# A change to a kernel

A Trainium2 kernel in Tile for eight cores. Each change is traced through the code before it is run; then its result is given, and at the end why.

## The inputs

From the reference program:

~~~python
D_MODEL = 1024
BATCH = 1
SEQ = 1024
DEPTH = 2
N_MIXERS = 2
D_TOK = 3 * D_MODEL // 4
D_MEM = D_MODEL - D_TOK
HG_EXPAND = 128
HG_HEADS = D_TOK // HG_EXPAND
HG_VDIM = D_TOK // HG_HEADS
HG_CHUNK = 64
GM_CHUNK = 128
GM_GROUPS = 6
GM_GDIM = D_TOK // GM_GROUPS
MEM_LEN = 256
MEM_HEADS = 4
MEM_HDIM = D_MEM // MEM_HEADS
D_FF = -(-8 * D_MODEL // (3 * 256)) * 256
N_A = (DEPTH + 1) // 2
N_B = DEPTH // 2
EPS = 1e-6
kernel_name = "hybrid_hgrn2_gmlp_memxattn"
_first_inputs = setup_float32
_narrow_inputs = setup_float32
~~~

The reference program's inputs, by name, type and shape, before any split over the cores:

~~~text
x: bfloat16 [1, 1024, 1024]
mem: bfloat16 [1, 256, 1024]
mix_norm: bfloat16 [2, 1024]
mem_norm: bfloat16 [2, 1024]
w_mem_kv: bfloat16 [2, 1024, 512]
w_out: bfloat16 [2, 1024, 1024]
hg_w_in: bfloat16 [1, 1024, 3328]
hg_lb: bfloat16 [3, 768]
hg_onorm: bfloat16 [1, 768]
gm_w_in: bfloat16 [1, 1024, 1792]
gm_ln_g: bfloat16 [1, 768]
gm_ln_b: bfloat16 [1, 768]
gm_ws: bfloat16 [1, 6, 128, 128]
gm_bs: bfloat16 [1, 6, 128]
ffn_norm: bfloat16 [2, 1024]
w_ffn_in: bfloat16 [2, 1024, 5632]
w_ffn_out: bfloat16 [2, 2816, 1024]
final_norm: bfloat16 [1024]
~~~

## The kernel

This version passes the check below. Parts that the changes do not touch are left out, as marked.

~~~python
import numpy as np
import concourse.bass as bass
import concourse.tile as tile
from concourse import mybir
from concourse.replica_groups import get_cc_xor_peer_info
from concourse.libnrt import logical_to_physical_core_id, PhysicalAddress, get_dma_mask_from_physical
BF = mybir.dt.bfloat16
F32 = mybir.dt.float32
H16 = mybir.dt.float16
U16 = mybir.dt.uint16
ACTF = mybir.ActivationFunctionType
ALU = mybir.AluOpType
AX = mybir.AxisListType
P = 128
D = 1024
KO = 8
NB = 2
T = 256
HPC = 3
DT = 384
FF = 2816
FH = 1408
NFT = 11
EPS = 1e-6
CHUNKS = [(0, 3), (3, 3), (6, 3), (9, 2)]
def input_shard_spec():
    return {
        "x": (None, ("core_a", "core_b"), None),
        "w_ffn_out": (None, "hbm", None),
    }
def _tables():
    tab = np.zeros((8, 20), np.float32)
    for r in range(8):
        j = r // 2
        for i in range(4):
            for m in range(4):
                tab[r, i * 4 + m] = 1.0 if i < m < j else 0.0
            tab[r, 16 + i] = 0.0 if i < j else -1.0e4
    cst = np.zeros((P, 128 + 32), np.float32)
    cst[:, 0:128] = np.eye(P)
    return tab, cst
def _peer(arm, rank):
    base = arm.logical - arm.logical % 8
    phys = logical_to_physical_core_id(base + rank, arm.node_id_4)
    pa = PhysicalAddress.from_phys(phys, node_id=arm.node_id_4)
    return dict(pid=pa.pnc, routing_id=pa.rid, dma_engine_mask=get_dma_mask_from_physical(arm.pa.phys, phys))
def kernel(tc, ins, outs):
    nc = tc.nc
    PSUM = bass.MemoryType.PSUM
    pools = [
        tc.tile_pool(name="cst", bufs=1),
        tc.tile_pool(name="wts", bufs=1),
        tc.tile_pool(name="act", bufs=1),
        tc.tile_pool(name="wrk", bufs=2),
        tc.tile_pool(name="ps", bufs=1, space=PSUM),
# ... lines 56 to 60 left out
def _body(tc, nc, ins, outs, cst, wts, act, wrk, ps):
    V, S, PE, G, SY = nc.vector, nc.scalar, nc.tensor, nc.gpsimd, nc.sync
    tab_np, _ = _tables()
    tab = nc.inline_tensor(tab_np, name="grp_tab")
    STW = 3 * 128 + 6
    st_s = act.tile([P, STW], BF, name="st_s")
    st_r = act.tile([P, 4, STW], BF, name="st_r")
    px = [act.tile([P, D], BF, name=f"px{b}") for b in range(NB)]
    rx = [[act.tile([P, D], BF, name=f"rx{e}{b}") for b in range(NB)] for e in range(2)]
    rx = rx + rx
    ls_s = [act.tile([P, 2], F32, name=f"ls_s{b}") for b in range(NB)]
    ls_r = [act.tile([P, 2], F32, name=f"ls_r{b}") for b in range(NB)]
    gat = [act.tile([P, 3, D], BF, name=f"gat{b}") for b in range(NB)]
    ones = cst.tile([P, 256], BF, name="ones")
    V.memset(ones[:], 1.0)
    ident32 = cst.tile([P, P], F32, name="ident32")
    V.memset(ident32[:], 0.0)
    tri = cst.tile([P, P], F32, name="tri")
    V.memset(tri[:], 1.0)
    rows = cst.tile([48, P], BF, name="rows")
    for n_, name in enumerate(("mix_norm", "ffn_norm", "mem_norm")):
        G.dma_start(out=rows[16 * n_:16 * n_ + 16, :], in_=ins[name][:, :].rearrange("l (k p) -> (l k) p", p=P))
    G.affine_select(out=ident32[:], in_=ident32[:], compare_op=ALU.not_equal, fill=1.0, base=0,
                    pattern=[[-1, P]], channel_multiplier=1)
    G.affine_select(out=tri[:], in_=tri[:], compare_op=ALU.is_ge, fill=0.0, base=0,
                    pattern=[[1, P]], channel_multiplier=-1)
    mhalf = cst.tile([P, 4], F32, name="mhalf")
# ... lines 88 to 90 left out
    ident = cst.tile([P, P], BF, name="ident")
    ident16 = cst.tile([P, P], H16, name="ident16")
# ... lines 93 to 98 left out
    with tc.collective(replica_groups=[list(range(8))], shared_outs=shared, sems=31) as cc:
        ET = mybir.EngineType
# ... lines 101 to 103 left out
def _main(tc, nc, ins, outs, cst, wts, act, wrk, ps, cc, tab, st_s, st_r, px, rx, ls_s, ls_r, gat, ident32, tri, ones, rows, ident, ident16, mhalf):
    V, S, PE, G, SY = nc.vector, nc.scalar, nc.tensor, nc.gpsimd, nc.sync
    POOL = mybir.EngineType.Pool
# ... lines 107 to 109 left out
    def bank(tag, dt=F32, name=None):
        n = 512 if dt == F32 else 1024
        return ps.tile([P, n], dt, tag=tag, bufs={"mm": 3, "acc": 3, "tr": 1, "wu": 1}[tag], name=name or tag)
    xb = [act.tile([P, D], BF, tag=f"xf{b}", name=f"xb{b}") for b in range(NB)]
    SY.dma_start(out=xb[0][:], in_=ins["x"][0, 0:P, :])
    S.dma_start(out=xb[1][:], in_=ins["x"][0, P:2 * P, :])
# ... lines 116 to 124 left out
    def wdma(out, in_):
        d = SY.dma_start(out=out, in_=in_)
        if held:
            tc.add_manual_dep(d.ins, held.pop().ins.name,
                              mybir.DependencyInfo(mybir.DependencyClass.Sync, mybir.DependencyReason.DATA), reason="states first")
        if len(dmas) >= 6:
            tc.add_manual_dep(d.ins, dmas[-6].ins.name,
                              mybir.DependencyInfo(mybir.DependencyClass.Sync, mybir.DependencyReason.DATA), reason="few in flight")
        dmas.append(d)
    def ko(ap):
        return ap.rearrange("(o p) n -> p o n", p=P)
    def slot(name):
        return wts.tile([P, KO * DT], BF, tag="wch", bufs=13, name=name)
    def cols_load(name, parts):
        t = slot(name)
        v = t[:].rearrange("p (o n) -> p o n", o=KO)
        for c, n, src in parts:
            m = 4 if n > P else 2
            for q in range(m):
                o = slice(q * KO // m, (q + 1) * KO // m)
                wdma(v[:, o, c:c + n], ko(src)[:, o, :])
        return v
    row4 = cst.tile([4, DT], BF, name="row4")
# ... lines 148 to 150 left out
    memb = [act.tile([P, D], BF, tag="xbn", bufs=2, name=f"memb{b}") for b in range(2)]
# ... lines 152 to 156 left out
    def load_wm(l):
        qsrc = [(0, P, w0[:, bass.ds(h128 + 3072, P)])] if l == 0 else []
        wm.append(cols_load(f"wm{l}", qsrc + [(P, P, ins["w_mem_kv"][l][:, bass.ds(h128, P)]),
                                       (2 * P, P, ins["w_mem_kv"][l][:, bass.ds(h128 + 256, P)])]))
    load_wm(0)
    wg = cols_load("wg", [(0, DT, w0[:, bass.ds(h384 + 2304, DT)])])
    tabt = cst.tile([P, 20], F32, name="tabt")
    SY.dma_start(out=tabt[:], in_=tab[bass.ds(pid, 1), :].broadcast_to([P, 20]))
    def rsqrt(out, in_, eps, scale=1.0):
        t = wrk.tile([P, 4], F32, tag="rsq", bufs=4, name="rsq")
        n = in_.shape[-1]
        V.tensor_scalar(t[:, 0:n], in_, scale, eps, ALU.mult, ALU.add)
        G.tensor_tensor(out, t[:, 0:n], mhalf[:, 0:n], ALU.pow)
    def n_sq(xt):
        ss = wrk.tile([P, 1], F32, tag="ss", bufs=3, name="ss")
        junk = wrk.tile([P, D], BF, tag="junk", bufs=1, name="junk")
        S.activation(junk[:], xt, ACTF.Square, accum_out=ss[:])
        return ss
    def n_rs(ss):
        r = wrk.tile([P, 1], F32, tag="rstd", bufs=4, name="rstd")
        rsqrt(r[:], ss[:], EPS, 1.0 / D)
        return r
    def n_xn(xt, r, out=None):
        xn = out if out is not None else wrk.tile([P, D], H16, tag="xn", bufs=2, name="xn")[:]
        V.tensor_scalar(xn, xt, r[:], None, ALU.mult)
        return xn
    def t_half(xn, half, tag="mm"):
        pt = bank(tag)
        for k in range(4):
            kk = half * 4 + k
            PE.matmul(pt[:, k * P:(k + 1) * P], lhsT=xn[:, kk * P:(kk + 1) * P], rhs=ident16[:], start=True, stop=True)
        return pt
    def t_evac(pt, half, g, out):
        V.tensor_tensor(out[:, half * 4:half * 4 + 4, :], pt[:].rearrange("p (k t) -> p k t", k=4),
                        g[:, half * 4:half * 4 + 4].unsqueeze(2).to_broadcast([P, 4, P]), ALU.mult)
    def norm_T(xn, g, out):
        for half in range(2):
            t_evac(t_half(xn, half), half, g, out)
    def hT_tile(b, name):
        return act.tile([P, KO, P], H16, tag=f"hT{b}", name=name)
    def mm_k(out, w, c0, n, rhs):
        for k in range(KO):
            PE.matmul(out, lhsT=w[:, k, c0:c0 + n], rhs=rhs[:, k, :], start=(k == 0), stop=(k == KO - 1))
    def send_pair(dst, src, sem, wait=2200):
        for arm in tc.SwitchCoreId([POOL], n=128):
            cc.remote_dma(dst, src, remote_sem=sem, **_peer(arm, (arm.logical % 8) ^ 1))
        cc.wait_inc(sem, 16, acquire=[dst], expected_ns=wait)
    wbank = bank("wu")
    def warm(n):
        for _ in range(n):
            PE.matmul(wbank[:, 0:256], lhsT=ones[:, 0:P], rhs=ones[:, 0:256], start=True, stop=True)
    warm(22)
    ss = [n_sq(xb[b][:]) for b in range(NB)]
    rA = n_rs(ss[0])
# ... lines 211 to 214 left out
    cols = cst.tile([P, 48], F32, name="cols")
# ... lines 216 to 228 left out
    c4 = cst.tile([P, 4, 3], F32, name="c4")
    V.tensor_copy(c4[:], r4[:, 0:12].rearrange("p (k d) -> p d k", d=4))
    hl = c4[:, 0:3, :]
    onrm = cst.tile([P, 3], F32, name="onrm")
    V.tensor_scalar(onrm[:], c4[:, 3, :], 0.5, None, ALU.mult)
    lbt = cst.tile([P, 6, 3], F32, name="lbt")
# ... lines 235 to 242 left out
    def proj_T(w, b):
        t = bank("acc")
        for i in range(HPC):
            mm_k(t[:, i * P:(i + 1) * P], w, i * P, P, hT[b])
        return t[:, 0:DT].rearrange("p (h t) -> p h t", h=HPC)
    mbig = cst.tile([P, 32], F32, name="mbig")
    mdia = cst.tile([P, 32], F32, name="mdia")
    s16 = cst.tile([P, 1], F32, name="s16")
    n16 = cst.tile([P, 1], F32, name="n16")
    mdu = cst.tile([P, 32], mybir.dt.int32, name="mdu")
# ... lines 253 to 260 left out
    scT = act.tile([P, NB, HPC, P], BF, name="scT")
    G.memset(scT[:].rearrange("p b h t -> p (b h t)").bitcast(F32), 0.0)
    kM = [act.tile([P, 2, 256], H16, name=f"kM{l}") for l in range(2)]
    for l in range(2):
        G.memset(kM[l][:].rearrange("p a b -> p (a b)").bitcast(F32), 0.0)
    def n_sq_v(xt):
        ss = wrk.tile([P, 1], F32, tag="ss", bufs=3, name="ssv")
        junk = wrk.tile([P, D], BF, tag="junk", bufs=1, name="junk")
        V.tensor_tensor_reduce(junk[:], xt, xt, 1.0, 0.0, ALU.mult, ALU.add, ss[:])
        return ss
    sg = act.tile([P, D], F32, tag="xr0", name="sg")[:, 0:768].rearrange("p (h t) -> p h t", h=HPC)
# ... lines 272 to 280 left out
    lb = cst.tile([P, 3, 3], F32, name="lb")
# ... lines 282 to 284 left out
    V.tensor_scalar(lb[:, 2, :], lbt[:, 5, :], -1.0, 1.0, ALU.mult, ALU.add)
    def mem_T_mm(k):
        pt = bank("mm")
        for u in range(2):
            for b in range(2):
                PE.matmul(pt[:, u * 256 + b * P:u * 256 + (b + 1) * P], lhsT=xm[b][:, (k + u) * P:(k + u + 1) * P], rhs=ident16[:], start=True, stop=True)
        return pt
    def mem_T_evac(l, mT, k, pt, dve=False):
        for u in range(2):
            if dve:
                V.tensor_scalar(mT[:, k + u, :], pt[:, u * 256:u * 256 + 256], gmem[l][:, k + u:k + u + 1], None, ALU.mult)
                continue
            S.activation(mT[:, k + u, :], pt[:, u * 256:u * 256 + 256], ACTF.Copy, scale=gmem[l][:, k + u:k + u + 1])
    mT0 = act.tile([P, KO, 256], H16, tag="m1", name="mT0")
    lf = [act.tile([P, DT], F32, tag=f"vg{i}", name=f"lf{i}")[:, 0:T] for i in range(2)]
    lf.append(wrk.tile([P, DT], F32, tag="sq", bufs=2, name="lf2")[:, 0:T])
    kT = act.tile([P, HPC, T], BF, tag="kT", name="kT")
    bb = act.tile([P, D], F32, tag="xr1", name="bb")[:, 0:768].rearrange("p (h t) -> p h t", h=HPC)
# ... lines 303 to 307 left out
    xmt = act.tile([P, 2, D], H16, tag="m0", name="xm")
    xm = [xmt[:, b, :] for b in range(2)]
    vt = act.tile([P, NB, DT], BF, name="vt")
    def tok_proj(out, w, hTb):
        for k in range(KO):
            PE.matmul(out, lhsT=hTb[:, k, :], rhs=w[:, k, :], start=(k == 0), stop=(k == KO - 1))
# ... lines 314 to 316 left out
    qT = act.tile([P, HPC, T], BF, name="qT")
    pqs = [proj_T(wq, b) for b in range(2)]
    ek = act.tile([P, HPC, T], BF, tag="x32", name="ek")
    kst = act.tile([P, HPC, T], BF, tag="x16", name="kst")
    def e_kst(i):
        V.tensor_tensor(kst[:, i, :], ek[:, i, :], kT[:, i, :], ALU.mult)
    kps = [bank("mm", BF), bank("tr", BF)]
    ktk = act.tile([P, HPC, NB, P], BF, tag="kb", name="ktk")
    def state_T(i):
        t, o = kps[i // 2], (i % 2) * 256
        for b in range(NB):
            PE.transpose(t[:, o + b * P:o + (b + 1) * P], kst[:, i, b * P:(b + 1) * P], ident[:])
    for i in range(HPC):
        for b in range(NB):
            c = slice(b * P, (b + 1) * P)
            V.tensor_tensor_scan(bb[:, i, c], ones[:, 0:P], lf[i][:, c], 0.0, ALU.mult, ALU.add)
        b2 = bb[:, i, :].rearrange("p (n t) -> p n t", t=P)
        V.tensor_tensor(lf[i].rearrange("p (n t) -> p n t", t=P), b2[:, :, P - 1:P].to_broadcast([P, 2, P]), b2, ALU.subtract)
        if i < 2:
            S.activation(vt[:, i, :], pvs[i][:, 0:DT], ACTF.Copy)
        S.activation(ek[:, i, :], lf[i], ACTF.Exp)
        if i:
            e_kst(i - 1)
            state_T(i - 1)
        if i == 1:
            S.activation(qT[:, :, 0:P], pqs[0], ACTF.Copy)
    dec = act.tile([P, HPC, NB], F32, name="dec")
    blast = bb[:].rearrange("p h (b t) -> p h b t", b=NB)[:, :, :, P - 1]
    ltot = act.tile([P, HPC], F32, name="ltot")
    V.tensor_scalar(xm[0], memb[0][:], rm[0][:], None, ALU.mult)
    e_kst(2)
    S.activation(dec[:], blast, ACTF.Exp)
    S.activation(qT[:, :, P:2 * P], pqs[1], ACTF.Copy)
    V.tensor_copy(ktk[:, 0:2].rearrange("p h b k -> p (h b k)"), kps[0][:, 0:512])
    state_T(2)
    def blk(t, b, u):
        return t[:, :, b * P:(b + 1) * P].rearrange("p h (n two u) -> p h n two u", two=2, u=u)
    def blk1(t, u):
        return t[:, :, :].rearrange("p h (n two u) -> p h n two u", two=2, u=u)
    def lvl_sub(hh, b):
        n = 64 // hh
        d = wrk.tile([P, HPC, P], F32, tag="dd", bufs=6, name=f"d{hh}")
        bv, dv = blk(bb, b, hh), blk1(d, hh)
        ref = bv[:, :, :, 0, hh - 1:hh].to_broadcast([P, HPC, n, hh])
        G.tensor_tensor(dv[:, :, :, 0, :], ref, bv[:, :, :, 0, :], ALU.subtract)
        G.tensor_tensor(dv[:, :, :, 1, :], bv[:, :, :, 1, :], ref, ALU.subtract)
        return d
    def mid_sub(b):
        d = wrk.tile([P, HPC, P], F32, tag="dd", bufs=6, name="db")
        b48 = bb[:, :, b * P:(b + 1) * P].rearrange("p h (n t) -> p h n t", t=16)
        G.tensor_tensor(d[:].rearrange("p h (n t) -> p h n t", t=16), b48, b48[:, :, :, 7:8].to_broadcast([P, HPC, 8, 16]), ALU.subtract)
        return d
    def lvl_exp(d, scale=1.0, e=None):
        e = wrk.tile([P, HPC, P], BF, tag="ee", bufs=4, name="e") if e is None else e
        S.activation(e[:], d, ACTF.Exp, scale=scale)
        return e
    xs = {hh: act.tile([P, HPC, T], BF, tag=f"x{hh}", name=f"x{hh}") for hh in (64, 32)}
    def lvl_mul(hh, b, e):
        ev, ov, kv, qv_ = blk1(e, hh), blk(xs[hh], b, hh), blk(kT, b, hh), blk(qT, b, hh)
        V.tensor_tensor(ov[:, :, :, 0, :], ev[:, :, :, 0, :], kv[:, :, :, 0, :], ALU.mult)
        V.tensor_tensor(ov[:, :, :, 1, :], ev[:, :, :, 1, :], qv_[:, :, :, 1, :], ALU.mult)
# ... lines 378 to 382 left out
    SA = act.tile([P, HPC, P], BF, name="SA")
    Sps = [bank("acc") for _ in range(3)]
    def state_mm(i, b):
        o = Sps[b][:, i * P:(i + 1) * P] if i < 2 else Sps[2][:, b * P:(b + 1) * P]
        PE.matmul(o, lhsT=ktk[:, i, b, :], rhs=vt[:, b, i * P:(i + 1) * P], start=True, stop=True)
        return o
    so = {(i, b): state_mm(i, b) for b in range(NB) for i in range(2)}
    for b in range(NB):
        so[2, b] = state_mm(2, b)
    pq = bank("tr")
    mm_k(pq[:, 0:P], wm[0], 0, P, hT[0])
    mm_k(pq[:, P:2 * P], wm[0], 0, P, hT[1])
    e64 = lvl_exp(d64[:])
    S.activation(SA[:, 0:2, :], Sps[0][:, 0:256].rearrange("p (h v) -> p h v", h=2), ACTF.Copy)
    S.activation(SA[:, 2, :], Sps[2][:, 0:P], ACTF.Copy)
    for i in range(HPC):
        st_last = V.scalar_tensor_tensor(st_s[:, i * P:(i + 1) * P], SA[:, i, :], dec[:, i, 1:2], so[i, 1], ALU.mult, ALU.add)
    V.tensor_scalar(xm[1], memb[1][:], rm[1][:], None, ALU.mult)
    d32 = lvl_sub(32, 0)
    db = mid_sub(0)
    d16 = lvl_sub(16, 0)
    for arm in tc.SwitchCoreId([POOL], n=128):
        r = arm.logical % 8
        for xr_ in (2, 4, 6):
            cc.remote_dma(st_r[:, r // 2, :], st_s[:], remote_sem=sem_st, **_peer(arm, r ^ xr_))
        tot = sum(bin(_peer(arm, r ^ xr_)["dma_engine_mask"]).count("1") for xr_ in (2, 4, 6))
        assert tot == 32, tot
    cc.wait_inc(sem_st, 32, acquire=[st_r[:]])
    eB = []
    for u in range(2):
        t = act.tile([P, D], BF, tag="xbn", bufs=2, name=f"eB{u}")
        eB += [t[:, v * DT:(v + 1) * DT].rearrange("p (h t) -> p h t", h=HPC) for v in range(2)]
    xs[16] = act.tile([P, HPC, T], BF, tag="x16", name="x16")
    qb = act.tile([P, HPC, T], BF, tag="vg0", name="qb")
    kb = act.tile([P, HPC, T], BF, tag="kb", name="kb")
    qst = act.tile([P, HPC, T], BF, tag="vg1", name="qst")
    qm0 = act.tile([P, T], H16, name="qm0")
    bs = [slice(b * P, (b + 1) * P) for b in range(NB)]
    vM = []
    def mem_k_mm(l, mT):
        pk = bank("mm")
        mm_k(pk[:, 0:256], wm[l], P, P, mT)
        return pk
    def mem_v_mm(l, mT, pk):
        for mt in range(2):
            for k in range(KO):
                PE.matmul(pk[:, 256 + mt * P:256 + (mt + 1) * P], lhsT=mT[:, k, mt * P:(mt + 1) * P], rhs=wm[l][:, k, 256:384],
                          start=(k == 0), stop=(k == KO - 1))
    def mem_kv_evac(l, pk):
        kk = kM[l]
        vv = act.tile([P, 2, P], H16, name=f"vM{l}")
        for hh in range(2):
            S.activation(kk[64 * hh:64 * hh + 64, hh, :], pk[64 * hh:64 * hh + 64, 0:256], ACTF.Copy)
        S.activation(vv[:], pk[:, 256:512].rearrange("p (a d) -> p a d", a=2), ACTF.Copy)
        vM.append(vv)
    ldt = act.tile([P, 4, HPC], F32, name="ldt")
    wl = act.tile([P, 2, 3, HPC], F32, name="wl")
    tmp = wrk.tile([P, 3, HPC, 4], F32, tag="wltmp", bufs=1, name="wltmp")
    def weights():
        V.tensor_tensor(ldt[:], st_r[:, :, 384:387], st_r[:, :, 387:390], ALU.add)
        V.tensor_tensor(tmp[:], ldt[:].rearrange("p m h -> p h m").unsqueeze(1).to_broadcast([P, 3, 3, 4]),
                        tabt[:, 0:12].rearrange("p (i m) -> p i m", i=3).unsqueeze(2).to_broadcast([P, 3, 3, 4]), ALU.mult)
        V.tensor_reduce(wl[:, 0], tmp[:], axis=AX.X, op=ALU.add)
        V.tensor_tensor(wl[:, 0], wl[:, 0], tabt[:, 16:19].unsqueeze(2).to_broadcast([P, 3, 3]), ALU.add)
        S.activation(wl[:, 0], wl[:, 0], ACTF.Exp)
        V.tensor_tensor(wl[:, 1], wl[:, 0], dec[:, :, 0].unsqueeze(1).to_broadcast([P, 3, 3]), ALU.mult)
    sw = act.tile([P, NB, 3, HPC, P], BF, name="sw")
    def weigh(b):
        for eng, s0, s1 in (((V, 0, 1), (G, 2, 3), (V, 1, 2)) if b == 0 else ((G, 0, 3),)):
            eng.tensor_tensor(sw[:, b, s0:s1], st_r[:, s0:s1, 0:DT].rearrange("p s (h v) -> p s h v", h=HPC),
                              wl[:, b, s0:s1].unsqueeze(3).to_broadcast([P, s1 - s0, HPC, P]), ALU.mult)
    def scores_mm(b):
        x64, x32, x16 = xs[64], xs[32], xs[16]
        pa = bank("acc")
        pbc = bank("acc" if b else "mm")
        t0 = b * P
        for i in range(HPC):
            c = i * P
            PE.matmul(pa[0:64, c + 64:c + 128], lhsT=x64[:, i, t0:t0 + 64], rhs=x64[:, i, t0 + 64:t0 + 128], start=True, stop=True)
        for i in range(HPC):
            c = i * P
            for u in range(2):
                o = 64 * u
                PE.matmul(pa[o:o + 32, c + o + 32:c + o + 64], lhsT=x32[:, i, t0 + o:t0 + o + 32],
                          rhs=x32[:, i, t0 + o + 32:t0 + o + 64], start=True, stop=True)
        for i in range(HPC):
            for u in range(4):
                o = 32 * u
                PE.matmul(pbc[o:o + 32, i * 32:i * 32 + 32], lhsT=x16[:, i, t0 + o:t0 + o + 32],
                          rhs=x16[:, i, t0 + o:t0 + o + 32], start=True, stop=True, tile_position=(0, o))
        for i in range(HPC):
            for u in range(4):
                o = 32 * u
                PE.matmul(pbc[o:o + 32, 128 + i * 32:128 + i * 32 + 32], lhsT=kb[:, i, t0 + o:t0 + o + 32],
                          rhs=qb[:, i, t0 + o:t0 + o + 32], start=True, stop=True, tile_position=(0, o))
        return pa, pbc
    def scores_evac(b, pa, pbc):
        pa3 = pa[:, 0:384].rearrange("p (h t) -> p h t", h=3)
        dd = wrk.tile([P, HPC, 32], F32, tag="dcomp", bufs=2, name="dcomp")
        V.tensor_tensor(dd[:], pbc[:, 0:96].rearrange("p (h t) -> p h t", h=3), mbig[:].unsqueeze(1).to_broadcast([P, 3, 32]), ALU.mult)
        V.copy_predicated(dd[:], mdu[:].unsqueeze(1).to_broadcast([P, 3, 32]), pbc[:, 128:224].rearrange("p (h t) -> p h t", h=3))
        for u in range(4):
            o = 32 * u
            if u % 2:
                S.activation(scT[o:o + 32, b, :, o:o + 32], dd[o:o + 32, :, :], ACTF.Copy)
            else:
                G.tensor_copy(scT[o:o + 32, b, :, o:o + 32], dd[o:o + 32, :, :])
        S.activation(scT[0:64, b, :, 64:128], pa3[0:64, :, 64:128], ACTF.Copy)
        V.tensor_copy(scT[0:32, b, :, 32:64], pa3[0:32, :, 32:64])
        V.tensor_copy(scT[64:96, b, :, 96:128], pa3[64:96, :, 96:128])
    def attn_mm(l, qmb, tag="acc"):
        pscore = bank(tag)
        PE.matmul(pscore[:], lhsT=qmb, rhs=kM[l][:].rearrange("p h m -> p (h m)"), start=True, stop=True)
        return pscore[:].rearrange("p (h m) -> p h m", h=2)
    def attn_max(s3):
        nm = wrk.tile([P, 4], F32, tag="nm", bufs=2, name="nm")
        V.tensor_reduce(nm[:, 0:2], s3, axis=AX.X, op=ALU.max)
        V.tensor_scalar(nm[:, 0:2], nm[:, 0:2], -0.125, None, ALU.mult)
        return nm
    def attn_exp(s3, nm):
        pr = wrk.tile([P, 2, 256], H16, tag="pr", bufs=2, name="pr")
        for hh in range(2):
            S.activation(pr[:, hh, :], s3[:, hh, :], ACTF.Exp, scale=0.125, bias=nm[:, hh:hh + 1], accum_out=nm[:, 2 + hh:3 + hh])
        return pr
    def attn_div(nm, pr):
        V.reciprocal(nm[:, 2:4], nm[:, 2:4])
        for hh in range(2):
            V.tensor_scalar(pr[:, hh, :], pr[:, hh, :], nm[:, 2 + hh:3 + hh], None, ALU.mult)
    def attn_T(pr):
        pT = bank("tr", H16)
        for hh in range(2):
            for mt in range(2):
                PE.transpose(pT[:, (hh * 2 + mt) * P:(hh * 2 + mt + 1) * P], pr[:, hh, mt * P:(mt + 1) * P], ident16[:])
        return pT
    def attn_Tc(pT):
        prT = wrk.tile([P, 4, P], H16, tag="prT", bufs=2, name="prT")
        V.tensor_copy(prT[:].rearrange("p a t -> p (a t)"), pT[:, 0:512])
        return prT
    def attn_o(l, prT, out):
        po = bank("mm")
        for hh in range(2):
            for mt in range(2):
                PE.matmul(po[64 * hh:64 * hh + 64, 0:P], lhsT=vM[l][:, mt, 64 * hh:64 * hh + 64], rhs=prT[:, hh * 2 + mt, :],
                          start=(mt == 0), stop=(mt == 1))
        S.activation(out, po[:, 0:P], ACTF.Copy)
    hd = [act.tile([P, 4, P], BF, tag=f"hd{b}", name=f"hd0{b}") for b in range(NB)]
    gts = [act.tile([P, DT], BF, tag=f"uT{b}", name=f"gate{b}") for b in range(NB)]
    def g_proj(b):
        pg = bank("acc")
        tok_proj(pg[:, 0:DT], wg, hT[b])
        return pg
    gth = {}
    def g_tanh(b, pg):
        gth[b] = wrk.tile([P, DT], F32, tag="sq", bufs=2, name="gth")
        S.activation(gth[b][:], pg[:, 0:DT], ACTF.Tanh, scale=0.5)
    def g_mul(b, pg):
        V.scalar_tensor_tensor(gts[b][:], gth[b][:], 1.0, pg[:, 0:DT], ALU.add, ALU.mult)
    def hg_mm(b):
        po = bank("acc")
        for i in range(HPC):
            o = po[:, i * P:(i + 1) * P]
            c = slice(i * P, (i + 1) * P)
            PE.matmul(o, lhsT=scT[:, b, i, :], rhs=vt[:, b, c], start=True, stop=False)
            if b:
                PE.matmul(o, lhsT=qst[:, i, P:2 * P], rhs=SA[:, i, :], start=False, stop=False)
            for s_ in range(3):
                PE.matmul(o, lhsT=qst[:, i, b * P:(b + 1) * P], rhs=sw[:, b, s_, i, :], start=False, stop=(s_ == 2))
        return po
    def hg_norm(b, po):
        sq = wrk.tile([P, DT], F32, tag="sq", bufs=2, name="sq")
        S.activation(sq[:], po[:, 0:DT], ACTF.Square)
        ss = wrk.tile([P, 3], F32, tag="ss3", bufs=2, name="ss3")
        V.tensor_reduce(ss[:], sq[:].rearrange("p (h v) -> p h v", h=3), axis=AX.X, op=ALU.add)
        r3 = wrk.tile([P, 3], F32, tag="r3", bufs=2, name="r3")
        rsqrt(r3[:], ss[:], EPS, 1.0 / P)
        return r3
    def hg_gate(b, po, r3):
        og = wrk.tile([P, DT], BF, tag="og", bufs=2, name="og")
        for i in range(HPC):
            c = slice(i * P, (i + 1) * P)
            V.scalar_tensor_tensor(og[:, c], po[:, c], r3[:, i:i + 1], gts[b][:, c], ALU.mult, ALU.mult)
        return og
    def hg_outT(b, og):
        pT = bank("tr", BF)
        for i in range(HPC):
            PE.transpose(pT[:, i * P:(i + 1) * P], og[:, i * P:(i + 1) * P], ident[:])
        V.tensor_tensor(hd[b][:, 0:3, :], pT[:, 0:384].rearrange("p (h t) -> p h t", h=3),
                        onrm[:].unsqueeze(2).to_broadcast([P, 3, P]), ALU.mult)
    held.append(st_last)
    load_wm(1)
    def load_wo(l):
        w = slot(f"wo{l}")
        v = w[:].rearrange("p (k n) -> p k n", k=3)
        m = wts.tile([P, D], BF, tag="wom", bufs=2, name=f"wom{l}")
        src = ins["w_out"][l, bass.ds(h384, DT), :].rearrange("(k p) n -> p k n", p=P)
        for k in range(3):
            wdma(v[:, k, :], src[:, k, :])
        wdma(m[:], ins["w_out"][l, bass.ds(h128 + 768, P), :])
        return lambda k, c: v[:, k, c] if k < 3 else m[:, c]
    def load_ffi(l):
        r = []
        for (c0, n) in CHUNKS:
            r.append([cols_load(f"ffi{l}{c0}{gu}", [(0, n * P, ins["w_ffn_in"][l][:, bass.ds(h1408 + (gu * FF + c0 * P), n * P)])])
                      for gu in range(2)])
        return r
    def load_ffo(l):
        r = []
        for (c0, n) in CHUNKS:
            v = slot(f"ffo{l}{c0}")[:].rearrange("p (k n) -> p k n", k=3)
            for k in range(n):
                wdma(v[:, k, :], ins["w_ffn_out"][l, (c0 + k) * P:(c0 + k + 1) * P, :])
            r.append(v)
        return r
    wo0 = load_wo(0)
    lng = cst.tile([P, 2, DT], BF, name="lng")
    SY.dma_start(out=lng[:, 0, :], in_=ins["gm_ln_g"][0:1, bass.ds(h384, DT)].broadcast_to([P, DT]))
    SY.dma_start(out=lng[:, 1, :], in_=ins["gm_ln_b"][0:1, bass.ds(h384, DT)].broadcast_to([P, DT]))
    h3 = SY.snap(h * 3)
    wsr = cst.tile([P, HPC, P], BF, name="wsr")
    SY.dma_start(out=wsr[:], in_=ins["gm_ws"][0, bass.ds(h3, 3), :, :].rearrange("g t s -> t g s"))
    bsr = cst.tile([1, DT], BF, name="bsr")
    SY.dma_start(out=bsr[:], in_=ins["gm_bs"][0:1, bass.ds(h3, 3), :].rearrange("o g t -> o (g t)"))
    gfin = cst.tile([P, D], BF, name="gfin")
    SY.dma_start(out=gfin[:], in_=ins["final_norm"][0:D].unsqueeze(0).broadcast_to([P, D]))
    ffi0 = load_ffi(0)
    ffo0 = load_ffo(0)
    wv1 = cols_load("wv1", [(0, DT, w1[:, bass.ds(h384 + 768, DT)])])
    wqm1 = wts.tile([P, KO, P], BF, tag="wom", bufs=2, name="wqm1")
    wdma(wqm1[:], ko(w1[:, bass.ds(h128 + 1536, P)]))
    wu1 = cols_load("wu1", [(0, DT, w1[:, bass.ds(h384, DT)])])
    wo1 = load_wo(1)
    ffi1 = load_ffi(1)
    ffo1 = load_ffo(1)
    pms = {k: mem_T_mm(k) for k in (0, 2, 4)}
    pg0 = g_proj(0)
    e32 = lvl_exp(d32[:])
    S.preload_act_table_set("exp_and_others")
    V.tensor_scalar(db[:], db[:], 80.0, -80.0, ALU.min, ALU.max)
    lvl_mul(64, 0, e64)
    e1 = lvl_exp(db[:])
    lvl_mul(32, 0, e32)
    e16 = lvl_exp(d16[:])
    V.tensor_tensor(qb[:, :, bs[0]], e1[:], qT[:, :, bs[0]], ALU.mult)
    e2 = lvl_exp(db[:], -1.0)
    lvl_mul(16, 0, e16)
    mem_T_evac(0, mT0, 0, pms[0])
    mem_T_evac(0, mT0, 2, pms[2], True)
    V.tensor_tensor(kb[:, :, bs[0]], e2[:], kT[:, :, bs[0]], ALU.mult)
    mem_T_evac(0, mT0, 4, pms[4])
    mem_T_evac(0, mT0, 6, mem_T_mm(6), True)
    eq = lvl_exp(bb[:, :, bs[0]])
    S.activation(qm0[:], pq[:, 0:256], ACTF.Copy)
    d64 = lvl_sub(64, 1)
    d32 = lvl_sub(32, 1)
    db1 = mid_sub(1)
    d16 = lvl_sub(16, 1)
    pa0, pbc0 = scores_mm(0)
    pk0 = mem_k_mm(0, mT0)
    mem_v_mm(0, mT0, pk0)
    V.tensor_tensor(qst[:, :, bs[0]], eq[:], qT[:, :, bs[0]], ALU.mult)
    scores_evac(0, pa0, pbc0)
    g_tanh(0, pg0)
    mem_kv_evac(0, pk0)
    sA = attn_mm(0, qm0[:, bs[0]], "mm")
    warm(4)
    weights()
    nmA = attn_max(sA)
    weigh(0)
    g_mul(0, pg0)
    prA = attn_exp(sA, nmA)
    po0 = hg_mm(0)
    mT1 = act.tile([P, KO, 256], H16, tag="m1", name="mT1")
    pms = {k: mem_T_mm(k) for k in (0, 2)}
    r30 = hg_norm(0, po0)
    attn_div(nmA, prA)
    mem_T_evac(1, mT1, 0, pms[0])
    mem_T_evac(1, mT1, 2, pms[2])
    pT = attn_T(prA)
    og0 = hg_gate(0, po0, r30)
    prT = attn_Tc(pT)
    pms = {k: mem_T_mm(k) for k in (4, 6)}
    mem_T_evac(1, mT1, 4, pms[4])
    warm(3)
    mem_T_evac(1, mT1, 6, pms[6])
    hg_outT(0, og0)
    attn_o(0, prT, hd[0][:, 3, :])
    pk1 = mem_k_mm(1, mT1)
    xr = [act.tile([P, D], F32, tag=f"xr{b}", name=f"xr{b}") for b in range(NB)]
    HS = [slice(0, 512), slice(512, 768), slice(768, 1024)]
    XS = [slice(0, 512), slice(512, 1024)]
    def send_parts(e, b, parts):
        for arm in tc.SwitchCoreId([POOL], n=128):
            to = _peer(arm, (arm.logical % 8) ^ 1)
            for p in parts:
                cc.remote_dma(rx[e][b][:, HS[p]], px[b][:, HS[p]], remote_sem=sem_x[e][b][p], **to)
        for p in parts:
            cc.wait_inc(sem_x[e][b][p], 16, acquire=[rx[e][b][:, HS[p]]], expected_ns=2200)
    fins = {}
    def fin1(b, half):
        if half == 0:
            fins[b] = wrk.tile([P, 3], F32, tag="ss2", bufs=3, name="ssf")
        V.tensor_tensor(xr[b][:, HS[half]], xr[b][:, HS[half]], rx[3][b][:, HS[half]], ALU.add)
        sq_half(xr[b], half, fins[b])
    def reduce_pair(e, b, mms, res_in):
        last = e == 3 and b == 1
        for p, sl_ in enumerate(HS):
            acc = bank("acc")
            a_ = acc[:, 0:sl_.stop - sl_.start]
            mms(a_, p)
            S.activation(px[b][:, sl_], a_, ACTF.Copy)
            V.tensor_tensor(xr[b][:, sl_], res_in[:, sl_], a_, ALU.add)
            if (p, last) == (1, True):
                send_parts(e, b, (0, 1))
                fin1(b, 0)
        send_parts(e, b, (2,) if last else (0, 1, 2))
    def out_proj(e, b, w, hdb, res):
        def mms(acc, p):
            for k in range(4):
                PE.matmul(acc, lhsT=hdb[:, k, :], rhs=w(k, HS[p]),
                          start=(k == 0), stop=(k == 3))
        reduce_pair(e, b, mms, res)
    hTn, ab = {}, {}
    def sq_half(xt, half, ss):
        junk = wrk.tile([P, D], BF, tag="junk", bufs=1, name="junk")
        S.activation(junk[:, HS[half]], xt[:, HS[half]], ACTF.Square, accum_out=ss[:, half:half + 1])
    def rs_halves(ss):
        t = wrk.tile([P, 4], F32, tag="rsq", bufs=4, name="rsq")
        r = wrk.tile([P, 1], F32, tag="rstd", bufs=4, name="rstd")
        V.tensor_scalar(t[:, 0:1], ss[:, 0:1], 1.0 / D, EPS, ALU.mult, ALU.add)
        V.tensor_scalar(t[:, 1:2], ss[:, 1:2], 1.0 / D, t[:, 0:1], ALU.mult, ALU.add)
        V.tensor_scalar(t[:, 2:3], ss[:, 2:3], 1.0 / D, t[:, 1:2], ALU.mult, ALU.add)
        G.tensor_tensor(r[:], t[:, 2:3], mhalf[:, 0:1], ALU.pow)
        return r
    def ab1(e, b, half):
        if half == 0:
            ab[b] = (act.tile([P, D], BF, tag="xbn", bufs=2, name=f"xn{e}{b}"), wrk.tile([P, 3], F32, tag="ss2", bufs=3, name="ss2"), e)
        t, ss, _ = ab[b]
        V.tensor_tensor(t[:, HS[half]], xr[b][:, HS[half]], rx[e][b][:, HS[half]], ALU.add)
        sq_half(t, half, ss)
    def ab2(b):
        t, ss, e = ab[b]
        ab[b] = (t, rs_halves(ss))
    def ab5(e, b):
        G.tensor_tensor(xr[b][:], xr[b][:], rx[e][b][:], ALU.add)
    def ab3(b):
        t, r = ab[b]
        xn = wrk.tile([P, D], H16, tag="xn", bufs=2, name="xn")
        for sl_ in XS:
            V.tensor_scalar(xn[:, sl_], t[:, sl_], r[:], None, ALU.mult)
        ab[b] = xn[:]
    def ab4(b, g, tag="acc"):
        hTn[b] = hT_tile(b, "hn")
        p0, p1 = t_half(ab[b], 0, tag), t_half(ab[b], 1, tag)
        t_evac(p0, 0, g, hTn[b])
        for k in range(4, 8):
            S.activation(hTn[b][:, k, :], p1[:, (k - 4) * P:(k - 3) * P], ACTF.Copy, scale=g[:, k:k + 1])
    def hooks(e, b, g, ks=(0, 1, 2, 4)):
        return {("i", ks[0]): [lambda: ab1(e, b, 0), lambda: ab1(e, b, 1)], ("i", ks[1]): [lambda: ab1(e, b, 2), lambda: ab2(b)],
                ("i", ks[2]): [lambda: ab3(b), lambda: ab5(e, b)], ("i", ks[3]): [lambda: ab4(b, g)]}
    def ffn_in(l, b, hTb, ffi, hk={}, tanh=False):
        aT = act.tile([P, 16, P], BF, tag=f"m{b}", name=f"aT{l}{b}")
        tiles = [(ci, c0, j) for ci, (c0, n) in enumerate(CHUNKS) for j in range(n)]
        pts = {}
        def evac(p):
# ... lines 747 to 749 left out
            aTv = aT[:, 2 * p:2 * p + n, :].rearrange("p u t -> p (u t)")
            sgt = wrk.tile([P, 256], F32, tag="sgt", bufs=2, name="sgt")
            if tanh:
                S.activation(sgt[:, 0:n * P], gate, ACTF.Tanh, scale=0.5)
                V.scalar_tensor_tensor(sgt[:, 0:n * P], sgt[:, 0:n * P], 1.0, gate, ALU.add, ALU.mult)
                V.scalar_tensor_tensor(aTv, sgt[:, 0:n * P], 0.5, up, ALU.mult, ALU.mult)
            else:
                S.activation(sgt[:, 0:n * P], gate, ACTF.Silu)
                V.tensor_tensor(aTv, sgt[:, 0:n * P], up, ALU.mult)
        early = (2,) if tanh else ()
        for c, (ci, c0, j) in enumerate(tiles):
            p, u = c // 2, c % 2
            if u == 0:
                pts[p] = bank("mm")
            for gu in range(2):
                mm_k(pts[p][:, gu * 256 + u * P:gu * 256 + (u + 1) * P], ffi[ci][gu], j * P, P, hTb)
            last = u == 1 or c == NFT - 1
            if last and p in early:
                evac(p)
            for f in hk.get(("i", c), ()):
                f()
            if last and p not in early:
                evac(p)
        return aT
    def ffn_out(l, e, b, aT, ffo, hk={}):
        for f in hk.get(("o", 0, -1), ()):
            f()
        def mms(acc, p):
            for ci, (c0, n) in enumerate(CHUNKS):
                for j in range(n):
                    c = c0 + j
                    PE.matmul(acc, lhsT=aT[:, c, :], rhs=ffo[ci][:, j, HS[p]],
                              start=(c == 0), stop=(c == NFT - 1))
                    for f in hk.get(("o", p, c), ()):
                        f()
        reduce_pair(e, b, mms, xr[b])
    out_proj(0, 0, wo0, hd[0], xb[0])
    weigh(1)
    mem_v_mm(1, mT1, pk1)
    for p in range(3):
        ab1(0, 0, p)
    ab2(0)
    ab3(0)
    warm(20)
    ab4(0, gffn[0])
    mem_kv_evac(1, pk1)
    hB = {}
    wsT = cst.tile([P, HPC, P], BF, name="wsT")
    def b_0():
        ab5(0, 0)
        V.tensor_scalar(db1[:], db1[:], 80.0, -80.0, ALU.min, ALU.max)
        hB["s"] = attn_mm(0, qm0[:, bs[1]])
        hB["pg"] = g_proj(1)
        hB["e64"], hB["e32"] = lvl_exp(d64[:]), lvl_exp(d32[:])
        lvl_exp(db1[:], e=eB[1])
        hB["nm"] = attn_max(hB["s"])
        lvl_mul(64, 1, hB["e64"])
        lvl_mul(32, 1, hB["e32"])
    def b_1():
        lvl_exp(d16[:], e=eB[0])
        lvl_exp(db1[:], -1.0, e=eB[2])
        hB["pr"] = attn_exp(hB["s"], hB["nm"])
        g_tanh(1, hB["pg"])
        lvl_exp(bb[:, :, bs[1]], e=eB[3])
        lvl_mul(16, 1, eB[0])
        V.tensor_tensor(qb[:, :, bs[1]], eB[1], qT[:, :, bs[1]], ALU.mult)
        V.tensor_tensor(kb[:, :, bs[1]], eB[2], kT[:, :, bs[1]], ALU.mult)
    def b_2():
        attn_div(hB["nm"], hB["pr"])
        g_mul(1, hB["pg"])
        V.tensor_tensor(qst[:, :, bs[1]], eB[3], qT[:, :, bs[1]], ALU.mult)
    def b_3():
        hB["sc"] = scores_mm(1)
        hB["prT"] = attn_Tc(attn_T(hB["pr"]))
        scores_evac(1, *hB["sc"])
    def b_4():
        attn_o(0, hB["prT"], hd[1][:, 3, :])
        wsp = bank("tr", BF)
        for g in range(HPC):
            PE.transpose(wsp[:, g * P:(g + 1) * P], wsr[:, g, :], ident[:])
        V.tensor_tensor(wsT[:], wsp[:, 0:384].rearrange("p (g t) -> p g t", g=3), tri[:].unsqueeze(1).to_broadcast([P, 3, P]), ALU.mult)
    def b_5():
        hB["po"] = hg_mm(1)
        hB["r3"] = hg_norm(1, hB["po"])
    def b_6():
        hB["og"] = hg_gate(1, hB["po"], hB["r3"])
    def b_7():
        hg_outT(1, hB["og"])
    hd1 = [act.tile([P, 4, P], BF, tag=f"hd{b}", name=f"hd1{b}") for b in range(NB)]
    vg, uT, qm1, pvv, puu, at = {}, {}, {}, {}, {}, {}
    def mix_v_mm(b):
        pv = bank("acc")
        tok_proj(pv[:, 0:DT], wv1, hTn[b])
        pvv[b] = pv
    def mix_v(b):
        pv = pvv[b]
        vg[b] = act.tile([P, DT], F32, tag=f"vg{b}", name=f"vg{b}")
        S.activation(vg[b][:], pv[:, 0:DT], ACTF.Gelu)
        st6 = wrk.tile([P, 6], F32, tag="st6", bufs=2, name="st6")
        V.bn_stats(st6[:], vg[b][:])
        V.bn_aggr(ls_s[b][:], st6[:])
        send_pair(ls_r[b][:], ls_s[b][:], sem_ls[b], None)
    def mix_q(b):
        pq_ = bank("tr")
        mm_k(pq_[:, 0:P], wqm1, 0, P, hTn[b])
        qm1[b] = act.tile([P, P], H16, name=f"qm1{b}")
        V.tensor_copy(qm1[b][:], pq_[:, 0:P])
    def mix_u_mm(b):
        pu = bank("acc")
        for i in range(HPC):
            mm_k(pu[:, i * P:(i + 1) * P], wu1, i * P, P, hTn[b])
        puu[b] = pu
    def mix_u(b):
        pu = puu[b]
        uT[b] = act.tile([P, HPC, P], BF, tag=f"uT{b}", name=f"uT{b}")
        S.activation(uT[b][:], pu[:, 0:384].rearrange("p (h t) -> p h t", h=3), ACTF.Gelu)
    def mix_ln1(b):
        sm = wrk.tile([P, 4], F32, tag="sm", bufs=2, name="sm")
        V.tensor_tensor(sm[:, 0:2], ls_s[b][:], ls_r[b][:], ALU.add)
        V.tensor_tensor(sm[:, 2:3], ls_s[b][:, 0:1], ls_r[b][:, 0:1], ALU.subtract)
        V.tensor_scalar(sm[:, 0:2], sm[:, 0:2], 0.5, None, ALU.mult)
        V.tensor_tensor(sm[:, 3:4], sm[:, 2:3], sm[:, 2:3], ALU.mult)
        V.scalar_tensor_tensor(sm[:, 1:2], sm[:, 3:4], 0.25, sm[:, 1:2], ALU.mult, ALU.add)
        rsqrt(sm[:, 3:4], sm[:, 1:2], EPS)
        vc = wrk.tile([P, DT], F32, tag="sq", bufs=2, name="vc")
        V.scalar_tensor_tensor(vc[:], vg[b][:], sm[:, 0:1], lng[:, 0, :], ALU.subtract, ALU.mult)
        return sm, vc
    def mix_ln2(b, sm, vc):
        vn = wrk.tile([P, DT], BF, tag="og", bufs=2, name="vn")
        V.scalar_tensor_tensor(vn[:], vc[:], sm[:, 3:4], lng[:, 1, :], ALU.mult, ALU.add)
        return vn
    def mix_sp(b, vn):
        psv = bank("mm")
        for g in range(HPC):
            o = psv[:, g * P:(g + 1) * P]
            PE.matmul(o, lhsT=vn[:, g * P:(g + 1) * P], rhs=wsT[:, g, :], start=True, stop=False)
            PE.matmul(o, lhsT=ones[0:1, 0:P], rhs=bsr[:, g * P:(g + 1) * P], start=False, stop=True)
        V.tensor_tensor(hd1[b][:, 0:3, :], uT[b][:], psv[:, 0:384].rearrange("p (g t) -> p g t", g=3), ALU.mult)
    def at_max(b):
        at[b] = [at[b], attn_max(at[b])]
    def at_exp(b):
        at[b] = [at[b][1], attn_exp(*at[b])]
    def at_T(b):
        at[b] = attn_Tc(attn_T(at[b][1]))
    def table(name):
        return lambda: S.preload_act_table_set(name)
    def m1_in(b):
        mix_v_mm(b)
        mix_v(b)
        mix_q(b)
        mix_u_mm(b)
        mix_u(b)
        S.preload_act_table_set("exp_and_others")
        at[b] = attn_mm(1, qm1[b][:])
    def m1_ln1(b):
        vn[b] = mix_ln1(b)
    def m1_ln2(b):
        vn[b] = mix_ln2(b, *vn[b])
    def m1_ao(b):
        attn_o(1, at[b], hd1[b][:, 3, :])
        mix_sp(b, vn[b])
    def m1_hooks(b, g):
        return {
# ... lines 913 to 920 left out
            ("o", 1, 4): [do(ab3, b)],
            ("o", 2, 4): [do(ab4, b, g, "mm")],
        }
    vn = {}
    def merge(*ds):
        r = {}
        for d in ds:
            for k, v in d.items():
                r.setdefault(k, []).extend(v)
        return r
    def do(f, *a):
        return lambda: f(*a)
    hk = {("i", 0): [b_0], ("i", 1): [b_1], ("i", 2): [b_2, b_3], ("i", 3): [b_4], ("i", 4): [b_5], ("i", 6): [b_6], ("i", 7): [b_7]}
    hk.update({
        ("i", 8): [do(out_proj, 0, 1, wo0, hd[1], xb[1])],
        ("o", 0, 0): [do(ab1, 0, 1, 0), do(ab1, 0, 1, 1)],
        ("o", 0, 2): [do(ab1, 0, 1, 2), do(ab2, 1)],
        ("o", 0, 9): [do(ab3, 1)],
        ("o", 1, 6): [do(ab4, 1, gffn[0], "mm")],
    })
    aT = ffn_in(0, 0, hTn[0], ffi0, hk, True)
    S.preload_act_table_set("gelu_and_others")
    ffn_out(0, 1, 0, aT, ffo0, hk)
    ab5(0, 1)
    hk = merge(hooks(1, 0, gmix[1]), m1_hooks(0, gffn[1]))
    aT = ffn_in(0, 1, hTn[1], ffi0, hk, True)
    ffn_out(0, 1, 1, aT, ffo0, hk)
    S.preload_act_table_set("gelu_and_others")
    ab5(2, 0)
    hk = merge(hooks(1, 1, gmix[1]), m1_hooks(1, gffn[1]))
    aT = ffn_in(1, 0, hTn[0], ffi1, hk, True)
    ffn_out(1, 3, 0, aT, ffo1, hk)
    S.preload_act_table_set("silu_and_others")
    def fin2(b):
        rs = rs_halves(fins[b])
        fin = act.tile([P, D], BF, tag=f"xf{b}", name=f"fin{b}")
        for half, sl_ in enumerate(XS):
            V.scalar_tensor_tensor(fin[:, sl_], xr[b][:, sl_], rs[:], gfin[:, sl_], ALU.mult, ALU.mult)
        for arm in tc.SwitchCoreId([POOL], n=128):
            r = arm.logical % 8
            for half, sl_ in enumerate(XS):
                if r >= 2 and r % 2 == b:
                    cc.remote_dma(gat[b][:, r // 2 - 1, sl_], fin[:, sl_], remote_sem=sem_g[b][half], **_peer(arm, 0))
                elif r == 0:
                    base = arm.logical
                    tot = 0
                    for q in range(2 + b, 8, 2):
                        sp = logical_to_physical_core_id(base + q, arm.node_id_4)
                        tot += bin(get_dma_mask_from_physical(sp, arm.pa.phys)).count("1")
                    cc.wait_inc(sem_g[b][half], tot, acquire=[gat[b][:, :, sl_]])
        o = outs[0][0].rearrange("(j b p) n -> b p j n", b=2, p=P)[b]
        SY.dma_start(out=o[:, 0, :], in_=fin[:])
        for half, sl_ in enumerate(XS):
            (SY if half else S).dma_start(out=o[:, 1:4, sl_], in_=gat[b][:, :, sl_])
    ab5(2, 1)
    aT = ffn_in(1, 1, hTn[1], ffi1, {("i", 0): [do(fin1, 0, 0), do(fin1, 0, 1)], ("i", 2): [do(fin1, 0, 2)], ("i", 4): [do(fin2, 0)]})
# ... lines 977 to 981 left out
~~~

## The check

Each version is built for the chip and then run in the instruction-level simulator with its race detector on. The run must end, and the outputs must be finite and agree with the reference within bounds. A version can fail by a data race, a semaphore race, a deadlock, NaN or inf, wrong values, a read of memory that it has not written, or a refusal by the build. The simulator fills memory that was never written with NaN and refuses most reads of bytes that still belong to an earlier tile. Tile gives a tile its slot at its first write; tiles of one tag take their slots in the order in which the code first writes them, while other ready work may be reordered; a deadlock over slots is found when the kernel is built. The race detector takes semaphore waits and drains, with what follows from them, as order. Queue order serves between TensorE's matmuls and transposes, except in the row-tile case below; on another engine it does not order a compute instruction's write after an earlier compute instruction's read, whatever the distance. It also counts as data races, when nothing orders them, two engines on one PSUM bank and 32-partition quadrant, reads included; two matmuls from different row tiles of one tiling mode into one bank and quadrant; and two Pool instructions in which different Q7 cores both read or both write the same 16 partitions, the cores being counted from each operand's start partition. A wait on an engine's compute instruction covers its earlier compute instructions. Most reads of SBUF or PSUM bytes last written under another tensor's name are refused, padding included.

## Change 1, to the kernel above

~~~diff
--- before.py
+++ after.py
@@ -428,11 +428,12 @@
             for k in range(KO):
                 PE.matmul(pk[:, 256 + mt * P:256 + (mt + 1) * P], lhsT=mT[:, k, mt * P:(mt + 1) * P], rhs=wm[l][:, k, 256:384],
                           start=(k == 0), stop=(k == KO - 1))
-    def mem_kv_evac(l, pk):
+    def mem_k_evac(l, pk):
         kk = kM[l]
-        vv = act.tile([P, 2, P], H16, name=f"vM{l}")
         for hh in range(2):
             S.activation(kk[64 * hh:64 * hh + 64, hh, :], pk[64 * hh:64 * hh + 64, 0:256], ACTF.Copy)
+    def mem_v_evac(l, pk):
+        vv = act.tile([P, 2, P], H16, name=f"vM{l}")
         S.activation(vv[:], pk[:, 256:512].rearrange("p (a d) -> p a d", a=2), ACTF.Copy)
         vM.append(vv)
     ldt = act.tile([P, 4, HPC], F32, name="ldt")
@@ -445,10 +446,11 @@
         V.tensor_reduce(wl[:, 0], tmp[:], axis=AX.X, op=ALU.add)
         V.tensor_tensor(wl[:, 0], wl[:, 0], tabt[:, 16:19].unsqueeze(2).to_broadcast([P, 3, 3]), ALU.add)
         S.activation(wl[:, 0], wl[:, 0], ACTF.Exp)
+    def weights_b():
         V.tensor_tensor(wl[:, 1], wl[:, 0], dec[:, :, 0].unsqueeze(1).to_broadcast([P, 3, 3]), ALU.mult)
     sw = act.tile([P, NB, 3, HPC, P], BF, name="sw")
     def weigh(b):
-        for eng, s0, s1 in (((V, 0, 1), (G, 2, 3), (V, 1, 2)) if b == 0 else ((G, 0, 3),)):
+        for eng, s0, s1 in (((V, 0, 1), (G, 2, 3), (G, 1, 2)) if b == 0 else ((G, 0, 3),)):
             eng.tensor_tensor(sw[:, b, s0:s1], st_r[:, s0:s1, 0:DT].rearrange("p s (h v) -> p s h v", h=HPC),
                               wl[:, b, s0:s1].unsqueeze(3).to_broadcast([P, s1 - s0, HPC, P]), ALU.mult)
     def scores_mm(b):
@@ -476,11 +478,13 @@
                 PE.matmul(pbc[o:o + 32, 128 + i * 32:128 + i * 32 + 32], lhsT=kb[:, i, t0 + o:t0 + o + 32],
                           rhs=qb[:, i, t0 + o:t0 + o + 32], start=True, stop=True, tile_position=(0, o))
         return pa, pbc
-    def scores_evac(b, pa, pbc):
-        pa3 = pa[:, 0:384].rearrange("p (h t) -> p h t", h=3)
+    def scores_dd(b, pbc):
         dd = wrk.tile([P, HPC, 32], F32, tag="dcomp", bufs=2, name="dcomp")
         V.tensor_tensor(dd[:], pbc[:, 0:96].rearrange("p (h t) -> p h t", h=3), mbig[:].unsqueeze(1).to_broadcast([P, 3, 32]), ALU.mult)
         V.copy_predicated(dd[:], mdu[:].unsqueeze(1).to_broadcast([P, 3, 32]), pbc[:, 128:224].rearrange("p (h t) -> p h t", h=3))
+        return dd
+    def scores_evac(b, pa, dd):
+        pa3 = pa[:, 0:384].rearrange("p (h t) -> p h t", h=3)
         for u in range(4):
             o = 32 * u
             if u % 2:
@@ -629,43 +633,47 @@
     mem_T_evac(0, mT0, 2, pms[2], True)
     V.tensor_tensor(kb[:, :, bs[0]], e2[:], kT[:, :, bs[0]], ALU.mult)
     mem_T_evac(0, mT0, 4, pms[4])
-    mem_T_evac(0, mT0, 6, mem_T_mm(6), True)
-    eq = lvl_exp(bb[:, :, bs[0]])
-    S.activation(qm0[:], pq[:, 0:256], ACTF.Copy)
+    pms[6] = mem_T_mm(6)
     d64 = lvl_sub(64, 1)
     d32 = lvl_sub(32, 1)
     db1 = mid_sub(1)
     d16 = lvl_sub(16, 1)
+    weights()
     pa0, pbc0 = scores_mm(0)
     pk0 = mem_k_mm(0, mT0)
+    eq = lvl_exp(bb[:, :, bs[0]])
+    dd0 = scores_dd(0, pbc0)
+    weights_b()
+    mem_T_evac(0, mT0, 6, pms[6], True)
+    V.tensor_tensor(qst[:, :, bs[0]], eq[:], qT[:, :, bs[0]], ALU.mult)
+    scores_evac(0, pa0, dd0)
+    weigh(0)
+    S.activation(qm0[:], pq[:, 0:256], ACTF.Copy)
+    g_tanh(0, pg0)
+    mem_k_evac(0, pk0)
+    po0 = hg_mm(0)
+    sA = attn_mm(0, qm0[:, bs[0]], "mm")
     mem_v_mm(0, mT0, pk0)
-    V.tensor_tensor(qst[:, :, bs[0]], eq[:], qT[:, :, bs[0]], ALU.mult)
-    scores_evac(0, pa0, pbc0)
-    g_tanh(0, pg0)
-    mem_kv_evac(0, pk0)
-    sA = attn_mm(0, qm0[:, bs[0]], "mm")
-    warm(4)
-    weights()
+    g_mul(0, pg0)
     nmA = attn_max(sA)
-    weigh(0)
-    g_mul(0, pg0)
+    r30 = hg_norm(0, po0)
     prA = attn_exp(sA, nmA)
-    po0 = hg_mm(0)
+    mem_v_evac(0, pk0)
     mT1 = act.tile([P, KO, 256], H16, tag="m1", name="mT1")
     pms = {k: mem_T_mm(k) for k in (0, 2)}
-    r30 = hg_norm(0, po0)
     attn_div(nmA, prA)
     mem_T_evac(1, mT1, 0, pms[0])
     mem_T_evac(1, mT1, 2, pms[2])
+    warm(8)
     pT = attn_T(prA)
+    prT = attn_Tc(pT)
     og0 = hg_gate(0, po0, r30)
-    prT = attn_Tc(pT)
+    attn_o(0, prT, hd[0][:, 3, :])
     pms = {k: mem_T_mm(k) for k in (4, 6)}
     mem_T_evac(1, mT1, 4, pms[4])
-    warm(3)
+    warm(6)
     mem_T_evac(1, mT1, 6, pms[6])
     hg_outT(0, og0)
-    attn_o(0, prT, hd[0][:, 3, :])
     pk1 = mem_k_mm(1, mT1)
     xr = [act.tile([P, D], F32, tag=f"xr{b}", name=f"xr{b}") for b in range(NB)]
     HS = [slice(0, 512), slice(512, 768), slice(768, 1024)]
@@ -790,9 +798,10 @@
         ab1(0, 0, p)
     ab2(0)
     ab3(0)
-    warm(20)
+    warm(34)
     ab4(0, gffn[0])
-    mem_kv_evac(1, pk1)
+    mem_k_evac(1, pk1)
+    mem_v_evac(1, pk1)
     hB = {}
     wsT = cst.tile([P, HPC, P], BF, name="wsT")
     def b_0():
@@ -820,15 +829,15 @@
         V.tensor_tensor(qst[:, :, bs[1]], eB[3], qT[:, :, bs[1]], ALU.mult)
     def b_3():
         hB["sc"] = scores_mm(1)
+        scores_evac(1, hB["sc"][0], scores_dd(1, hB["sc"][1]))
+    def b_4():
         hB["prT"] = attn_Tc(attn_T(hB["pr"]))
-        scores_evac(1, *hB["sc"])
-    def b_4():
-        attn_o(0, hB["prT"], hd[1][:, 3, :])
         wsp = bank("tr", BF)
         for g in range(HPC):
             PE.transpose(wsp[:, g * P:(g + 1) * P], wsr[:, g, :], ident[:])
         V.tensor_tensor(wsT[:], wsp[:, 0:384].rearrange("p (g t) -> p g t", g=3), tri[:].unsqueeze(1).to_broadcast([P, 3, P]), ALU.mult)
     def b_5():
+        attn_o(0, hB["prT"], hd[1][:, 3, :])
         hB["po"] = hg_mm(1)
         hB["r3"] = hg_norm(1, hB["po"])
     def b_6():
~~~

### Trace

1. The hunks in order.
 - `mem_kv_evac` is split into `mem_k_evac` (`kM[l]`, reads pk columns 0:256) and `mem_v_evac` (`vM{l}`, columns 256:512).
 - `weights()` loses its last line to `weights_b()` (`wl[:, 1]`).
 - `weigh(0)`: slice 1:2 of `sw[:, 0]` moves from V to G.
 - `scores_evac` is split; `scores_dd(b, pbc)` makes `dd` (tag `dcomp`, 2 bufs).
 - The main sequence is reordered: `pms[6]` gets its own line, and its evacuation into `mT0[:, 6:8, :]` moves down. `weights`, `weigh`, `hg_mm`, `attn_mm`, `mem_v_mm`, `g_mul`, `hg_norm` and `attn_o` move as well; `warm` counts become 8 and 6.
 - `warm(20)` becomes 34, and the layer 1 call is split in two.
 - `b_3`, `b_4`, `b_5`: `attn_T` moves to `b_4`, `attn_o` to `b_5`.

2. Split evacuation. For l=0, `mem_k_evac(0, pk0)` is traced before `mem_v_mm(0, mT0, pk0)`, which writes the same bank. Can the K half be spoiled? The `start=True` of a V group clears written bits over the bank and leaves data alone, as the Trainium skill's PSUM page states, and the K group is already complete. ACT's read and the later PE write share a bank, and Tile serializes same-bank pairs of two engines in one tensor. `vM.append` for l=0 runs before `attn_o(0, ...)`, and for l=1 before layer 1's `attn_o(1, ...)`. Index order stays 0, 1. This closes.

3. `weights` and `weights_b`. `wl[:, 0]` is written by the reduce, the add and the Exp; `weights_b()` reads it along with `dec[:, :, 0]`, which was written at the `S.activation(dec[:], blast, ...)` line. `weigh(0)` reads `wl[:, 0, s0:s1]`, traced after `weights()`. `weigh(1)` reads `wl[:, 1]`, after `weights_b()`. `st_r` is acquired by `cc.wait_inc(sem_st, 32, acquire=[st_r[:]])`, which is earlier. Both are written before they are read.

4. `weigh(0)` on G. Operands are `sw`, `st_r` and `wl`, all SBUF, so the rule against GpSimd on PSUM is not touched. The two G instructions write slices 2:3 and 1:2, which are disjoint bytes, over the same 128 partitions, so each Q7 core keeps its own 16. Between these two no cross-core access appears.

5. Slots of tag `mm` (three). In trace order:
 - `pms` 0, 2, 4 take a, b, c.
 - `pms[6]` takes a, after the evacuation of 0.
 - `pbc0` takes b, after the evacuation of 2.
 - `pk0` takes c, after the evacuation of 4.
 - `sA` takes b, after `scores_dd(0, pbc0)`, which is traced above `attn_mm`.
 - The next `pms` 0 takes a, after `mem_T_evac(0, mT0, 6, pms[6], True)`; `pms` 2 takes b, after `attn_exp`.
 - `attn_o` takes c, after `mem_v_evac(0, pk0)`; `pms` 4 and 6 take a and b; `pk1` takes c.
 Every release is traced ahead of the next claim, so no slot cycle appears here.

6. Tags `acc` and `tr`. `pg0`, `pa0` and `po0` are three live `acc` banks that follow `Sps[0..2]`, whose readers came earlier. `out_proj` next needs the `pa0` slot, released by `scores_evac(0, pa0, dd0)`, and then the `pg0` slot, released by `g_mul(0, pg0)`. On `tr`, `pq` is read by the `qm0` copy before `attn_T(prA)`. In `b_4`, `attn_Tc` consumes the `tr` bank before `wsp` claims it. In `b_0` and `b_3` the `acc` order stays `s`, `pg`, `pa`, `pbc`, with `s` read in `b_1`. These close.

7. Who writes `mT0` before `mem_k_mm(0, mT0)`? The new order reads:
 `pms[6] = mem_T_mm(6)`
 ...
 `pk0 = mem_k_mm(0, mT0)`
 `eq = lvl_exp(...)`, `dd0 = scores_dd(0, pbc0)`, `weights_b()`
 `mem_T_evac(0, mT0, 6, pms[6], True)`.
 The callee is `mm_k(pk[:, 0:256], wm[l], P, P, mT)`, a loop over k from 0 to 7 with `rhs=rhs[:, k, :]`.
 - Trip k=0 reads `mT0[:, 0, :]`, written by `mem_T_evac(0, mT0, 0, pms[0])`.
 - Trip k=3 reads row 3, written by the evacuation of 2, which covers k+u = 2 and 3.
 - Trip k=5 reads row 5, from the evacuation of 4.
 - Trip k=6 reads `mT0[:, 6, :]` and trip k=7 reads `mT0[:, 7, :]`. `mem_T_evac` with k=6 is what writes these rows, and it is traced after the matmuls.

8. Does scheduling rescue that? `mem_T_mm(6)` only fills the PSUM bank; it does not touch `mT0`. Tile takes its dependencies from the traced order, so the later V write of rows 6 and 7 is a write after the matmul's read. V is made to wait for those matmuls, and the matmuls do not wait for V. Before the change the evacuation stood on the line `mem_T_evac(0, mT0, 6, mem_T_mm(6), True)`, above `mem_k_mm`, so the dependency ran the other way. No schedule that respects the new edges supplies the rows in time.

9. What do the bytes hold? `mT0` is an `act` tile of tag `m1`, `[P, 8, 256]` H16, 4096 bytes per partition. Its printed writers are the four evacuations. Rows 6 and 7 are bytes 3072 to 4095. No printed line writes that slot earlier; `mT1` and the `aT` tiles of the tag come later. Lines 303 to 307 are left out, yet `pms` for k=6 is produced and evacuated at the printed lines. The read therefore meets bytes never written under this name, which the simulator fills with NaN. `mem_v_mm(0, mT0, pk0)` is traced after the evacuation and reads good rows, so the K half is the part that is hit.

10. Remaining places. `po0 = hg_mm(0)` reads `scT`, `qst` and `sw`, all traced above it. `g_mul` follows `g_tanh`. `warm` writes only `wbank`, and its PE order suffices. `attn_o(0, prT, hd[0][:, 3, :])` now precedes `hg_outT`; they write rows 3 and 0:3 of `hd[0]`, which are disjoint. In `b_5`, `attn_o` uses `hB["prT"]`, set in `b_4`, and `out_proj` at ("i", 8) reads `hd[1]` afterwards.

11. Weighing. The slots, banks and engine move hold up. One fault stands, and it is met on every schedule: k=6 and k=7 of `mem_k_mm(0, mT0)` read rows of `mT0` that are not yet written. The forecast is a refused or NaN-filled read of unwritten memory, ahead of any NaN seen in an output.

Verdict before the run: it reads memory that it has not written, or goes out of bounds (chance of passing: 3 in 100).

### Result

The version read memory that it had not written, or went out of bounds.

~~~text
concourse.bass_interp.WorkerFailure: Worker process crashed during simulation: 1 (exit code 1), 2 (exit code 1), 3 (exit code 1), 4 (exit code 1), 5 (exit code 1), 6 (exit code 1), 7 (exit code 1), 8 (exit code 1)
Worker 1 raised RuntimeError: Attempt to read data for sbuf tensor mT0_369 (id: 68) accessed memory that's uninitialized
(The other workers' errors are in this exception's `raised`, and on stderr.)
~~~

## Trying a fix

Step 7 found this fault. The message's `mT0_369` is the tile `mT0`, read at k=6 and k=7 by `mem_k_mm(0, mT0)` before the moved evacuation writes those rows. Moving the matmuls below it keeps the change's vector order; layer 1 already evacuates first.

~~~diff
--- before.py
+++ after.py
@@ -641,9 +641,9 @@
     weights()
     pa0, pbc0 = scores_mm(0)
-    pk0 = mem_k_mm(0, mT0)
     eq = lvl_exp(bb[:, :, bs[0]])
     dd0 = scores_dd(0, pbc0)
     weights_b()
     mem_T_evac(0, mT0, 6, pms[6], True)
+    pk0 = mem_k_mm(0, mT0)
     V.tensor_tensor(qst[:, :, bs[0]], eq[:], qT[:, :, bs[0]], ALU.mult)
     scores_evac(0, pa0, dd0)
~~~

All four evacuations of `mT0` now precede both readers, so Tile makes the matmuls wait for rows 6 and 7. No `mm` bank is claimed on the lines crossed: the order stays `pbc0`, `pk0`, `sA`, each after its slot's release. No new bank or SBUF byte is used. The remaining risk is a fault in the rest of the reordering that the early stop hid; the recount of `acc`, `tr` and `sq` finds none. Chance of passing: 90 in 100.

The patched version passed the check.

The run confirms that writing rows 6 and 7 before `mem_k_mm(0, mT0)` cures the fault, and that the rest of the reordering passes this check; it was not run on a chip. Apart from the place of `pk0`, the change stays whole. Given up is the matmuls' place ahead of `dd0` and `weights_b()` in the trace. Moving the evacuation up to just above the old `pk0` line would also order it.

## Why change 1 failed

The rule, from Tile's dependency tracking, is that order follows the traced accesses: of the writes to its bytes, a read waits only for those traced above it, and a write traced below it waits for the read. Before the change, `mem_T_evac(0, mT0, 6, mem_T_mm(6), True)` stood above the K matmuls and protected them.

A chip (not run) would be harmed: the contraction would take in whatever bytes lay in rows 6 and 7, so the `kM[0]` keys and the attention scores would be wrong.

The trace in hindsight. Steps 7 and 8 decided it, and they hold. Step 9 rested partly on left-out lines 303 to 307 and on no earlier user of that slot; the message settles that the left-out lines had not filled the bytes read. A deadlock over slots is found when the kernel is built, and the failing version reached the simulator, so the build had found none in the orders of steps 5 and 6. The patched version keeps the same order of `mm` claims, and it passed the whole check. Recounting 4096 bytes per partition and bytes 3072 to 4095 agrees: 8 × 256 × 2, and a start at 6 × 512.

To carry over. When a change splits a produce-and-evacuate line and moves the evacuation down, check every reader traced between its old and its new place for bytes whose needed write is now traced later; a loop over the whole buffer hides such a read.
